# A change to a kernel

A Trainium2 kernel in Tile for eight cores. Each change is traced through the code before it is run; then its result is given, and at the end why.

## The inputs

From the reference program:

~~~python
D_MODEL = 2048
BATCH = 1
SEQ = 512
DEPTH = 1
DEC_BATCH = 1
DEC_SEQ = 256
PAST_LEN = 128
ATTN_HEADS = 16
ATTN_HEAD_DIM = 128
ATTN_WIDTH = ATTN_HEADS * ATTN_HEAD_DIM
DILATED_PATTERNS = ((128, 1), (512, 4), (2048, 16))
N_BUCKETS = 32
BUCKET_MAX_DIST = 1024
SSM_HEADS = 32
SSM_HEAD_DIM = 64
SSM_WIDTH = SSM_HEADS * SSM_HEAD_DIM
SSM_GROUPS = 4
SSM_HEADS_PER_GROUP = SSM_HEADS // SSM_GROUPS
SSM_STATE = 128
CONV_WIDTH = 5
CHUNK = 128
CONV_CH = SSM_WIDTH + 2 * SSM_GROUPS * SSM_STATE
MIX_WIDTH = ATTN_WIDTH + SSM_WIDTH
IN_COLS = 4 * ATTN_WIDTH + SSM_WIDTH + CONV_CH + 2 * SSM_HEADS
EPS = 1e-6
kernel_name = "hybrid_dilated_attn_ssd_encoder"
_drawn_inputs = setup_float32
def setup_float32(seed: int = 0) -> dict:
    key = jax.random.key(0)
    ks = jax.random.split(key, 16)
    f32 = jnp.float32
    dt0 = jnp.exp(jax.random.uniform(ks[8], (DEPTH, SSM_HEADS), f32) * (math.log(0.1) - math.log(0.001))
                  + math.log(0.001))
    dt1 = jnp.exp(jax.random.uniform(ks[9], (DEPTH, SSM_HEADS), f32) * (math.log(0.1) - math.log(0.001))
                  + math.log(0.001))
    return {
        "x_prompt": jax.random.normal(ks[0], (BATCH, SEQ, D_MODEL), f32),
        "x_sample": jax.random.normal(ks[1], (DEC_BATCH, DEC_SEQ, D_MODEL), f32),
        "pre_norm_g": 1.0 + 0.1 * jax.random.normal(ks[2], (DEPTH, D_MODEL), f32),
        "w_in": jax.random.normal(ks[3], (DEPTH, D_MODEL, IN_COLS), f32) * D_MODEL ** -0.5,
        "rel_bias_table": 0.5 * jax.random.normal(ks[4], (N_BUCKETS, ATTN_HEADS), f32),
        "attn_norm_g": 1.0 + 0.1 * jax.random.normal(ks[5], (DEPTH, ATTN_WIDTH), f32),
        "conv_w": jax.random.normal(ks[6], (DEPTH, CONV_WIDTH, CONV_CH), f32) * CONV_WIDTH ** -0.5,
        "conv_b": 0.02 * jax.random.normal(ks[7], (DEPTH, CONV_CH), f32),
        "dt_bias_fwd": dt0 + jnp.log(-jnp.expm1(-dt0)),
        "dt_bias_bwd": dt1 + jnp.log(-jnp.expm1(-dt1)),
        "a_log_fwd": jnp.log(jax.random.uniform(ks[10], (DEPTH, SSM_HEADS), f32, 1.0, 16.0)),
        "a_log_bwd": jnp.log(jax.random.uniform(ks[11], (DEPTH, SSM_HEADS), f32, 1.0, 16.0)),
        "d_skip": 1.0 + 0.1 * jax.random.normal(ks[12], (DEPTH, SSM_HEADS), f32),
        "ssm_norm_g": 1.0 + 0.1 * jax.random.normal(ks[13], (DEPTH, SSM_WIDTH), f32),
        "w_out": jax.random.normal(ks[14], (DEPTH, MIX_WIDTH, D_MODEL), f32) * MIX_WIDTH ** -0.5,
        "post_norm_g": 1.0 + 0.1 * jax.random.normal(ks[15], (DEPTH, D_MODEL), f32),
    }
def setup_float32(seed=0):
    import zlib
    import numpy as np
    out = dict(_drawn_inputs(seed))
    spreads = {}
    factors = {'conv_b': 2.956}
    for name, (base, spread) in spreads.items():
        noise = np.random.default_rng([zlib.crc32(name.encode()), seed]).standard_normal(out[name].shape)
        drawn = base * np.exp(spread * noise) if base else spread * noise
        out[name] = __import__('jax').numpy.asarray(drawn.astype(out[name].dtype))
    for name, factor in factors.items():
        out[name] = (out[name] * factor).astype(out[name].dtype)
    return out
def setup_inputs():
    return {k: jnp.asarray(v).astype(jnp.bfloat16) for k, v in setup_float32(0).items()}
~~~

## The kernel

This version passes the check below. Parts that the changes do not touch are left out, as marked.

~~~python
import contextlib
import math
import numpy as np
import ml_dtypes
import concourse.bass as bass
from concourse import mybir
BF = mybir.dt.bfloat16
F32 = mybir.dt.float32
AF = mybir.ActivationFunctionType
OP = mybir.AluOpType
AX = mybir.AxisListType
G8 = [list(range(8))]
# ... lines 13 to 37 left out
def _consts():
    i = np.arange(128)
    u, l = i[:, None], i[None, :]
    mats = np.stack([u == l, u <= l, u >= l, u > l, u < l, np.ones((128, 128), bool)], 1)
    mats = mats.astype(np.float32).astype(ml_dtypes.bfloat16)
# ... lines 43 to 58 left out
def _body(tc, nc, ins, outs):
    pid = nc.sync.partition_id()
    grp = nc.vector.snap(nc.vector.partition_id() // 2)
    mats_np, oneh_np = _consts()
    mats_d = nc.inline_tensor(mats_np, name="c_mats")
    oneh_d = nc.inline_tensor(oneh_np, name="c_onehot")
    scr = nc.dram_tensor("bias_scr", [2, 128, 1024], F32)
# ... lines 66 to 68 left out
    xp, xs_in = ins["x_prompt"], ins["x_sample"]
    sync, act, dve, pool, pe = nc.sync, nc.scalar, nc.vector, nc.gpsimd, nc.tensor
    with contextlib.ExitStack() as st:
        cp = st.enter_context(tc.sbuf_pool(name="const", bufs=1))
        wp = st.enter_context(tc.sbuf_pool(name="work", bufs=2))
        hp = st.enter_context(tc.sbuf_pool(name="hpool", bufs=1))
        pj = st.enter_context(tc.psum_pool(name="pj", bufs=3))
        ptr = st.enter_context(tc.psum_pool(name="ptr", bufs=2))
        pe_ = st.enter_context(tc.psum_pool(name="pe", bufs=2))
        py = st.enter_context(tc.psum_pool(name="py", bufs=1))
        wps_stack = contextlib.ExitStack()
        wps = wps_stack.enter_context(tc.sbuf_pool(name="ssmw", bufs=2))
        x96 = cp.tile([128, 2048], BF, name="x96", tag="b4a")[0:96, :]
        sync.dma_start(out=x96[0:64, :], in_=xp[0, bass.ds(pid * 64, 64), :])
        sync.dma_start(out=x96[64:96, :], in_=xs_in[0, bass.ds(pid * 32, 32), :])
        mats = cp.tile([128, 6, 128], BF, name="mats")
        ident = mats[:, 0, :]
# ... lines 86 to 88 left out
        act.dma_start(out=ident, in_=mats_d[:, 0, :])
        act.dma_start(out=prow[:], in_=ins["pre_norm_g"][0].rearrange("(k p) -> k p", p=128))
        warm = wps.tile([128, 512], BF, name="warm", bufs=1)
# ... lines 92 to 96 left out
        def w_tile(name):
            return cp.tile([128, 16, 264], BF, name=name, tag="w256", bufs=3)
        def load_w(name, off):
            t = w_tile(name)[:, :, 0:256]
            for h in range(2):
                sync.dma_start(out=t[:, h * 8:(h + 1) * 8, :], in_=wsrc[:, h * 8:(h + 1) * 8, bass.ds(off, 256)])
            return t
        bv = w_tile("bvt")[:].rearrange("p a b -> p (a b)")[:, 0:4096].bitcast(F32).rearrange("p (h c) -> p h c", h=2)
        w_xs = w_tile("w_xs")[:, :, 0:256]
        def load_bcxs(k0, k1):
            hs = slice(k0, k1)
            sync.dma_start(out=w_bc[:, hs, :], in_=wsrc[:, hs, bass.ds(pid * 128 + 12288, 128)])
            sync.dma_start(out=w_xs[:, hs, :], in_=wsrc[:, hs, bass.ds(pid * 256 + 10240, 256)])
        load_bcxs(0, 4)
        qrow = cp.tile([22, 128], BF, name="qrow")
        def load_rows():
            cw, cb = ins["conv_w"], ins["conv_b"]
            sync.dma_start(out=qrow[0:10, :], in_=cw[0, :, bass.ds(pid * 256, 256)])
            sync.dma_start(out=qrow[10:15, :], in_=cw[0, :, bass.ds(pid * 128 + 2048, 128)])
            sync.dma_start(out=qrow[15:17, :], in_=cb[:, bass.ds(pid * 256, 256)])
            sync.dma_start(out=qrow[17:18, :], in_=cb[:, bass.ds(pid * 128 + 2048, 128)])
            sync.dma_start(out=qrow[18:20, :], in_=ins["attn_norm_g"][0].rearrange("(k p) -> k p", p=128))
            sync.dma_start(out=qrow[20:22, :], in_=ins["ssm_norm_g"][0].rearrange("(k p) -> k p", p=128))
# ... lines 120 to 122 left out
        tz = wps.tile([128, 6, 256], BF, name="tz", bufs=1)
        u = [wps.tile([128, 776], BF, name=f"u{i}", bufs=1) for i in range(3)]
# ... lines 125 to 129 left out
        act.dma_start(out=tabb[0:32, :], in_=ins["rel_bias_table"][:, :])
        act.dma_start(out=oneh[:], in_=oneh_d[:])
        ones32 = cp.tile([96, 128], F32, name="ones32")
        pool.memset(ones32[:], 1.0)
        wps_ = py.tile([128, 512], F32, name="warmps", tag="y")
        def warm_pe(n, w=512):
            for _ in range(n):
                pe.matmul(wps_[:, 0:w], lhsT=warm[:, 128:256], rhs=warm[:, 0:w], start=True, stop=True)
        warm_pe(6)
        gpre = cp.tile([128, 16], BF, name="gpre")
# ... lines 140 to 146 stand in the diff
        hTs = [hp.tile([128, n, 8, 32], BF, name=f"hTs{c}", offset=k0 * 1536 + n * 1024) for c, (k0, n) in enumerate(CH)]
# ... lines 148 to 154 stand in the diff
                for k in range(nk):
                    pe.transpose(tp[:, k, 0:96], x96[:, (k0 + k) * 128:(k0 + k + 1) * 128], ident[0:96, 0:96])
                dve.tensor_tensor(out=hloc[:, k0:k0 + nk, :], in0=tp[:, 0:nk, 0:96],
                                  in1=gpre[:, k0:k0 + nk].unsqueeze(2).broadcast_to([128, nk, 96]), op=OP.mult)
                if c in (1, 2, 3):
                    k1 = CH[c + 1][0]
                    dve.tensor_copy(out=w_bc[0:1, k1:k1 + 1, 0:1], in_=hloc[0:1, k0:k0 + 1, 0:1])
                    dve.tensor_copy(out=w_xs[0:1, k1:k1 + 1, 0:1], in_=hloc[0:1, k0:k0 + 1, 0:1])
                    load_bcxs(k1, k1 + 4)
                r = cc.sems[c]
                n = cc.remote_dma_broadcast_einops(hTp[c][:], hloc[:, k0:k0 + nk, 0:64], remote_sem=r, repeat="R p k t -> S p k R t")
                n += cc.remote_dma_broadcast_einops(hTs[c][:], hloc[:, k0:k0 + nk, 64:96], remote_sem=r, repeat="R p k t -> S p k R t")
                incs.append(n)
            load_rows()
            ss = cp.tile([96, 2], F32, name="ssx")
            for j in range(2):
                act.activation(tz[0:96, 0:4, :].rearrange("p a b -> p (a b)"), x96[:, j * 1024:j * 1024 + 1024], AF.Square, accum_out=ss[:, j:j + 1])
            rx = cp.tile([96, 2], F32, name="rx")
            dve.tensor_tensor(out=rx[:, 0:1], in0=ss[:, 0:1], in1=ss[:, 1:2], op=OP.add)
            act.activation(rx[:, 0:1], rx[:, 0:1], AF.Sqrt, scale=1.0 / 2048, bias=mhalf[0:96, 24:25])
            dve.reciprocal(out=rx[:, 1:2], in_=rx[:, 0:1])
            rdiag = cp.tile([96, 96], F32, name="rdiag")
            dve.tensor_scalar(out=rdiag[:], in0=ident[0:96, 0:96], scalar1=rx[:, 1:2], scalar2=None, op0=OP.mult)
            def bias_mm(h):
                for i in range(2):
                    psv = ptr.tile([128, 512], F32, name="psv", tag="tp")
# ... lines 181 to 220 stand in the diff
            return hTs[where[k][0]][:, where[k][1]].rearrange("p r t -> p (r t)")
        def h_tok(k, t):
            if t < 4:
                return h_prompt(k)[:, t * 128:(t + 1) * 128]
            return h_sample(k)[:, (t - 4) * 128:(t - 3) * 128]
        cwf = cp.tile([128, 18], F32, name="cwf")
        gatt = cp.tile([128, 4], F32, name="gatt")
        gssm = gatt[:, 2:4]
        pa = [pj.tile([128, 512], F32, name="pa", tag="pj") for _ in range(3)]
# ... lines 230 to 232 left out
            return cwf[:, j:j + 1]
        def evac_u(i):
            for src, (o, n, r_) in zip((pa[i], pb[i]), rT):
                dve.tensor_tensor(out=u[i][:, o + 2 + 4 * (o > 0):o + 2 + 4 * (o > 0) + n], in0=src[:, 0:n], in1=r_, op=OP.mult)
        for c, (k0, nk) in enumerate(CH):
            for i, (w, j) in enumerate(((w_bc, 0), (w_xs, 0), (w_xs, 1))):
                for k in range(k0, k0 + nk):
# ... lines 240 to 257 stand in the diff
            act.activation(acc, u[i][:, 0:772], AF.Identity, scale=cw(i, 0), bias=cw(i, 5))
            yield
            for n in range(1, 5):
                p_ = prod[n % 2]
                act.activation(p_, u[i][:, n:n + 772], AF.Copy, scale=cw(i, n))
                pool.tensor_tensor(out=acc, in0=acc, in1=p_, op=OP.add)
                yield
            yield from conv_gate(acc, out)
        def conv_gate(acc, out):
            th = wps.tile([128, 772], F32, name="th", bufs=1)
            act.activation(th[:], acc, AF.Tanh)
            yield
            for o, a_, n in ((0, 0, 512), (512, 516, 256)):
                dve.scalar_tensor_tensor(out=out[:, o:o + n], in0=th[:, a_:a_ + n], scalar=1.0, in1=acc[:, a_:a_ + n],
                                         op0=OP.add, op1=OP.mult)
            yield
        def conv_steps(i, out):
            u_ = u[i]
            acc = wps.tile([128, 772], F32, name="acc", bufs=2)
            dve.tensor_scalar(out=acc[:], in0=u_[:, 0:772], scalar1=cw(i, 0), scalar2=cw(i, 5), op0=OP.mult, op1=OP.add)
            yield
            for n in range(1, 5):
                dve.scalar_tensor_tensor(out=acc[:], in0=u_[:, n:n + 772], scalar=cw(i, n), in1=acc[:], op0=OP.mult, op1=OP.add)
# ... lines 281 to 287 left out
        def zs_tile(t):
            ps = pj.tile([128, 512], F32, name="pz", tag="pj")
            for k in range(16):
                pe.matmul(ps[:, 0:264], lhsT=h_tok(k, t), rhs=w_zs[:, k, :], start=k == 0, stop=k == 15)
            act.activation(tz[:, t, :], ps[:, 0:256], AF.Tanh, scale=rn[:, 1, t:t + 1])
            act.activation(zg[:, t, :], ps[:, 0:256], AF.Copy, scale=rn[:, 1, t:t + 1])
            act.activation(dtr[:, t, :], ps[:, 256:264], AF.Copy, scale=rn[:, 0, t:t + 1])
        bc_loc = wps.tile([128, 768], BF, name="bc_loc", bufs=1)
        xsT = [wps.tile([128, 768], BF, name=f"xsT{j}", bufs=1) for j in range(2)]
        c0, c1, c2 = conv_steps(0, bc_loc), conv_steps(1, xsT[0]), conv_split(2, xsT[1])
        bc_all = cp.tile([128, 8, 768], BF, name="bc_all", tag="t12", bufs=2)
# ... lines 299 to 312 left out
        with tc.collective(replica_groups=G8, shared_outs=[bc_all[:]], sems=1) as cc:
            n = cc.remote_dma_broadcast_einops(bc_all[:], bc_loc[:], remote_sem=cc.sems[0], repeat="R p t -> S p R t")
            cc.wait_inc(cc.sems[0], n, acquire=[bc_all[:]])
# ... lines 316 to 325 left out
        sync.dma_start(out=gpost[:], in_=ins["post_norm_g"][0].partition_broadcast(128))
        w_v = load_w("w_v", pid * 256 + 4096)
        w_za = load_w("w_za", pid * 256 + 6144)
        mats32 = cp.tile([128, 6, 128], F32, name="mats32", tag="s2")
        pool.tensor_copy(out=mats32[:], in_=mats[:])
# ... lines 331 to 333 left out
        zga = cp.tile([128, 2, 768], BF, name="zga", tag="b4a")
        done = set()
        P_, S_ = (0, 512, h_prompt, 2), (512, 256, h_sample, 4)
        def proj_units(w, j, name, evac, parts=(P_, S_)):
            for o, n, rhs, step in parts:
                ps = pj.tile([128, 512], F32, name="pq", tag="pj")
# ... lines 340 to 349 left out
            done.add(name)
        def v_units(t):
            ps = pj.tile([128, 512], F32, name="pz", tag="pj")
            for k in range(16):
                pe.matmul(ps[:, 0:256], lhsT=h_tok(k, t), rhs=w_v[:, k, :], start=k == 0, stop=k == 15)
                if k % 4 == 3:
                    if k == 15:
                        act.activation(vn[:, t, :], ps[:, 0:256], AF.Copy, scale=rn[:, 0, t:t + 1])
                    yield 0.525
            done.add(("v", t))
        def za_evac(h):
            def f(ps, o, n):
                tza = wp.tile([128, 512], BF, name="tza", bufs=1)
                z1 = wp.tile([128, 512], F32, name="z1", bufs=1)
                dve.tensor_tensor(out=z1[:, 0:n], in0=ps[:, 0:n], in1=rT[o > 0][2], op=OP.mult)
                act.activation(tza[:, 0:n], z1[:, 0:n], AF.Tanh, scale=0.5)
                return lambda: dve.scalar_tensor_tensor(out=zga[:, h, o:o + n], in0=tza[:, 0:n], scalar=1.0, in1=z1[:, 0:n],
                                                        op0=OP.add, op1=OP.mult)
            return f
        def scaled(dst, h, c):
            def f(ps, o, n):
                dve.scalar_tensor_tensor(out=dst[:, h, o:o + n], in0=ps[:, 0:n], scalar=c, in1=rT[o > 0][2], op0=OP.mult, op1=OP.mult)
            return f
        def all_units():
            for h in range(2):
                yield from proj_units(w_q, h, ("q", h), scaled(qT, h, SC))
            for h in range(2):
                yield from proj_units(w_k, h, ("k", h), scaled(kT, h, 1.0))
            for t in (4, 5):
                yield from v_units(t)
            for h in range(2):
                yield from proj_units(w_za, h, ("zs", h), za_evac(h), (S_,))
            for t in range(4):
# ... lines 383 to 389 stand in the diff
            while us > 0.2:
                c = next(units, None)
                if c is None:
                    return
                us -= c
        def fill_until(name):
            while name not in done:
                if next(units, None) is None:
                    return
        dve.tensor_tensor(out=dtr[:], in0=dtr[:], in1=dtb[:].unsqueeze(1).broadcast_to([128, 6, 8]), op=OP.add)
# ... lines 400 to 403 left out
        act.activation(dabs[:], dabs[:], AF.Exp, scale=-1.0)
        act.activation(ea[:], alog[:], AF.Exp)
        act.activation(dabs[:], dabs[:], AF.Ln, bias=1.0)
        diagD = wps.tile([128, 2, 128], BF, name="diagD", bufs=1)
        for j in range(2):
            dve.tensor_tensor(out=diagD[:, j, :].rearrange("p (h c) -> p h c", h=2), in0=ident.rearrange("p (h c) -> p h c", h=2),
                              in1=dsk[:, 2 * j:2 * j + 2].unsqueeze(2).broadcast_to([128, 2, 64]), op=OP.mult)
        dt = cp.tile([128, 6, 8], F32, name="dt")
        dve.scalar_tensor_tensor(out=dt[:].rearrange("p t h -> p (t h)"), in0=dtrf, scalar=0.0, in1=dabs[:], op0=OP.max, op1=OP.add)
        adt = cp.tile([128, 2, 6, 4], F32, name="adt")
        for di in range(2):
            dve.scalar_tensor_tensor(out=adt[:, di], in0=dt[:, :, di * 4:di * 4 + 4], scalar=-1.0,
                                     in1=ea[:, di * 4:di * 4 + 4].unsqueeze(1).broadcast_to([128, 6, 4]), op0=OP.mult, op1=OP.mult)
        V = {}
        for t in range(6):
            for di in range(2):
                V[di, t] = wps.tile([128, 4, 128], BF, name=f"V{di}", bufs=4)
                if t < 4:
                    pool.tensor_tensor(out=V[di, t][:], in0=mats[:, 1 + di, :].unsqueeze(1).broadcast_to([128, 4, 128]),
                                       in1=adt[:, di, t, :].unsqueeze(2).broadcast_to([128, 4, 128]), op=OP.mult)
        fill(6.3)
        BCT = cp.tile([128, 2, 768], BF, name="BCT", tag="m0")
        BT, CT = BCT[:, 0, :], BCT[:, 1, :]
        dve.tensor_copy(out=BT, in_=bc_all[:, bass.ds(grp, 1), :].rearrange("p a t -> p (a t)"))
        dve.tensor_copy(out=CT, in_=bc_all[:, bass.ds(grp + 4, 1), :].rearrange("p a t -> p (a t)"))
# ... lines 429 to 432 left out
        Bn = wps.tile([128, 6, 128], BF, name="Bn", bufs=1)
        xn = wps.tile([128, 6, 256], BF, name="xn", bufs=1)
        def nat(t):
            tp = ptr.tile([128, 8, 128], BF, name="tp", tag="tp")
            pe.transpose(tp[:, 0, :], xsT[0][:, t * 128:(t + 1) * 128], ident)
            pe.transpose(tp[:, 1, :], xsT[1][:, t * 128:(t + 1) * 128], ident)
            pe.transpose(tp[:, 2, :], BT[:, t * 128:(t + 1) * 128], ident)
            dve.tensor_copy(out=xn[:, t, :], in_=tp[:, 0:2, :].rearrange("p a b -> p (a b)"))
            act.copy(Bn[:, t, :], tp[:, 2, :])
# ... lines 442 to 444 left out
        for i, (m, src) in enumerate(((1, adf), (3, adf), (2, adb), (4, adb), (5, adf), (5, adb))):
            pe.matmul(psc[:, i, :], lhsT=mats32[:, m, :], rhs=src, start=True, stop=True)
        eacd = cp.tile([128, 6, 6, 4], F32, name="eacd")
        act.activation(eacd[:].rearrange("p a t h -> p (a t h)"), psc[:].rearrange("p a b -> p (a b)"), AF.Exp)
        eac, cd = eacd[:, 0:4], eacd[:, 4:6]
        wst = cp.tile([128, 2, 6, 4], F32, name="wst")
        for di in range(2):
            dve.tensor_tensor(out=wst[:, di], in0=dt[:, :, di * 4:di * 4 + 4], in1=eac[:, 1 + 2 * di], op=OP.mult)
# ... lines 453 to 459 stand in the diff
            def weigh(c):
                xw = wps.tile([128, 256], BF, name="xw", bufs=6)
                dve.tensor_tensor(out=v4(xw[:]), in0=v4(xn[:, c, :]), in1=bch(wst[:, di, c, :]), op=OP.mult)
                return xw
            cur, xw = None, weigh(seq[0])
            yield
            for n, (a_, b_) in enumerate(zip(seq[:-1], seq[1:])):
# ... lines 467 to 470 left out
                pb16 = wps.tile([128, 256], BF, name=f"prev{di}_{b_}", bufs=1)
                if cur is None:
                    act.copy(pb16[:], pst)
                    if len(seq) > 2:
                        cur = wps.tile([128, 256], F32, name="cur", bufs=4)
                        dve.tensor_copy(out=cur[:], in_=pst)
                else:
                    nxt = wps.tile([128, 256], F32, name="cur", bufs=4)
                    dve.tensor_tensor(out=v4(nxt[:]), in0=v4(cur[:]), in1=bch(cd[:, di, a_, :]), op=OP.mult)
                    dve.tensor_tensor(out=nxt[:], in0=nxt[:], in1=pst, op=OP.add)
                    act.copy(pb16[:], nxt[:])
# ... lines 482 to 487 left out
        fill(1.05)
        while gens:
            for g_ in list(gens):
                if next(g_, 0) == 0:
                    gens.remove(g_)
                else:
                    fill(1.05)
# ... lines 495 to 498 left out
        def ssm_decay(t):
            pse = pe_.tile([128, 512], F32, name="pse", tag="e")
            pe.matmul(pse[:], lhsT=mats[:, 3, :], rhs=V[0, t][:].rearrange("p h l -> p (h l)"), start=True, stop=False)
            pe.matmul(pse[:], lhsT=mats[:, 4, :], rhs=V[1, t][:].rearrange("p h l -> p (h l)"), start=False, stop=True)
            if t + 4 < 6:
                for di in range(2):
                    pool.tensor_tensor(out=V[di, t + 4][:], in0=mats[:, 1 + di, :].unsqueeze(1).broadcast_to([128, 4, 128]),
                                       in1=adt[:, di, t + 4, :].unsqueeze(2).broadcast_to([128, 4, 128]), op=OP.mult)
# ... lines 507 to 510 left out
            for di in range(2):
                x_ = wps.tile([128, 256], BF, name=f"xf{di}")
                dve.tensor_tensor(out=v4(x_[:]), in0=v4(xn[:, t, :]), in1=bch(dt[:, t, di * 4:di * 4 + 4]), op=OP.mult)
                xfs[di, t] = x_
            cbs = []
            for di in range(2):
                cbm = wps.tile([128, 128], BF, name=f"cbm{di}")
                dve.tensor_tensor(out=cbm[:], in0=psb[:, 0:128], in1=mats[:, 1 + di, :], op=OP.mult)
                cbs.append(cbm)
            def masks():
                for di in range(2):
                    m_ = wps.tile([128, 4, 128], BF, name=f"Mt{di}")
                    dve.tensor_tensor(out=m_[:], in0=E_[:], in1=cbs[di][:].unsqueeze(1).broadcast_to([128, 4, 128]), op=OP.mult)
                    Mts[di, t] = m_
            return masks
        def ssm_out(t):
# ... lines 527 to 538 left out
            for di in dirs:
                yo = wps.tile([128, 256], F32, name=f"yo{di}")
                dve.tensor_tensor(out=v4(yo[:]), in0=v4(pso[:, di * 256:di * 256 + 256]), in1=bch(eac[:, 2 * di, t, :]), op=OP.mult)
                ys.append(yo)
            if len(ys) > 1:
                pool.tensor_tensor(out=ys[0][:], in0=ys[0][:], in1=ys[1][:], op=OP.add)
            def gate():
                yt = wps.tile([128, 256], F32, name="yt")
                dve.tensor_tensor(out=yt[:], in0=psy[:], in1=ys[0][:], op=OP.add)
                pool.tensor_tensor(out=yg[:, t, :], in0=yt[:], in1=zg[:, t, :], op=OP.mult)
                ysq = wps.tile([128, 256], BF, name="ysq")
                act.activation(ysq[:], yg[:, t, :], AF.Square, accum_out=sss[:, t:t + 1])
            return gate
        def ssm_trans(t):
            tp = ptr.tile([128, 8, 128], BF, name="tp", tag="tp")
            for j in range(2):
                pe.transpose(tp[:, j, :], yg[:, t, j * 128:(j + 1) * 128], ident)
# ... lines 556 to 562 stand in the diff
                gate = None
            fill(1.05)
            if masks:
                masks()
            if 1 <= t < 7:
                gate = ssm_out(t - 1)
                fill(1.05)
            if t >= 3:
                ssm_trans(t - 3)
        mixS_all = [cp.tile([128, 8, 768], BF, name=f"mixS_all{j}", tag="t12", bufs=2) for j in range(2)]
        sss_all = cp.tile([128, 8, 6], F32, name="sss_all")
        with tc.collective(replica_groups=G8, shared_outs=[sss_all[:]] + [t[:] for t in mixS_all], sems=3) as cc:
            parts = ((sss_all, sss[:]), (mixS_all[0], mixS[:, 0, :]), (mixS_all[1], mixS[:, 1, :]))
            ns = [cc.remote_dma_broadcast_einops(dst[:], src, remote_sem=cc.sems[j], repeat="R p t -> S p R t")
                  for j, (dst, src) in enumerate(parts)]
            for j, (dst, src) in enumerate(parts):
                cc.wait_inc(cc.sems[j], ns[j], acquire=[dst[:]])
        wps_stack.close()
        fp = st.enter_context(tc.sbuf_pool(name="fin", bufs=1))
# ... lines 582 to 588 left out
        def group_rms():
            sp = sss_all[:].rearrange("p (g two) t -> p g two t", two=2)
            dve.tensor_tensor(out=rg[:, 0], in0=sp[:, :, 0, :], in1=sp[:, :, 1, :], op=OP.add)
            dve.tensor_scalar(out=rg[:, 0], in0=rg[:, 0], scalar1=1.0 / 512, scalar2=EPS, op0=OP.mult, op1=OP.add)
            pool.tensor_tensor(out=rg[:, 1].rearrange("p g t -> p (g t)"), in0=rg[:, 0].rearrange("p g t -> p (g t)"),
                               in1=mhalf[:, 0:24], op=OP.pow)
        def out_ssm_units(t):
            tmp = fp.tile([128, 256], F32, name="tmp", tag="tmp", bufs=2)
            for g in range(4):
                ps = pj.tile([128, 512], F32, name="pz", tag="pj") if g % 2 == 0 else ptr.tile([128, 512], F32, name="pzt", tag="tp")
                o = ps[:, 0:256]
                for i in range(4):
                    R, j = 2 * g + i // 2, i % 2
                    pe.matmul(o, lhsT=mixS_all[j][:, R, t * 128:(t + 1) * 128], rhs=w_o[1][:, 2 * R + j, :], start=i == 0, stop=i == 3)
                r_ = rg[:, 1, g, t:t + 1]
                if g == 0:
                    act.activation(tmp[:], o, AF.Copy, scale=r_)
                else:
                    dve.scalar_tensor_tensor(out=osb[:, t, :] if g == 3 else tmp[:], in0=o, scalar=r_, in1=tmp[:],
                                             op0=OP.mult, op1=OP.add)
                yield 0.525
            done.add(("s", t))
        def out_ssm(t):
            for _ in out_ssm_units(t):
                pass
        PTp = [cp.tile([128, 4, 512], BF, name=f"PTp{h}") for h in range(2)]
        PTs = [cp.tile([128, 2, 256], BF, name=f"PTs{h}") for h in range(2)]
        def softmax(h, t):
# ... lines 617 to 619 left out
            sn = wp.tile([128, 512], F32, name="sn", bufs=3)
            nm = wp.tile([128, 3], F32, name="nm", bufs=4)
            o = 384 - 128 * it
            dve.tensor_tensor_reduce(out=sn[:, 0:nk], in0=pss[:, 0:nk], in1=TB[:, h, o:o + nk], scale=-1.0, scalar=3.0e38,
                                     op0=OP.add, op1=OP.min, accum_out=nm[:, 0:1])
            pr = wp.tile([128, 512], BF, name="pr", bufs=3)
            act.activation(pr[:, 0:nk], sn[:, 0:nk], AF.Exp, scale=-1.0, bias=nm[:, 0:1], accum_out=nm[:, 1:2])
            def normalize():
                dve.reciprocal(out=nm[:, 2:3], in_=nm[:, 1:2])
                dve.tensor_scalar(out=pr[:, 0:nk], in0=pr[:, 0:nk], scalar1=nm[:, 2:3], scalar2=None, op0=OP.mult)
            def transpose():
                tp = ptr.tile([128, 8, 128], BF, name="tp", tag="tp")
                for jt in range(nk // 128):
                    pe.transpose(tp[:, jt, :], pr[:, jt * 128:(jt + 1) * 128], ident)
                dst = PTp[h] if t < 4 else PTs[h]
                dve.tensor_copy(out=dst[:, :, it * 128:(it + 1) * 128], in_=tp[:, 0:nk // 128, :])
            return normalize, transpose
        gh = cp.tile([128, 2], F32, name="gh")
        dve.tensor_scalar(out=gh[:], in0=gatt[:, 0:2], scalar1=0.5, scalar2=None, op0=OP.mult)
        mixA = cp.tile([128, 2, 768], BF, name="mixA", tag="m0")
        osq = cp.tile([128, 2, 768], BF, name="osq")
        def pv_mm(h, smp):
            po = pj.tile([128, 512], F32, name="po", tag="pj")
# ... lines 643 to 646 left out
        def pv_gate(h, po, o, c, n):
            dve.scalar_tensor_tensor(out=mixA[:, h, o:o + n], in0=po[:, c:c + n], scalar=gh[:, h:h + 1], in1=zga[:, h, o:o + n],
                                     op0=OP.mult, op1=OP.mult)
# ... lines 650 to 655 left out
        def sumsq(t0, t1):
            psq = py.tile([128, 8], F32, name="psq", tag="y")
            for t in range(t0, t1):
                for h in range(2):
                    pe.matmul(psq[:, t:t + 1], lhsT=osq[:, h, t * 128:(t + 1) * 128], rhs=mats[:, 5, 0:1], start=h == 0, stop=h == 1)
            dve.tensor_copy(out=sso[:, t0:t1], in_=psq[:, t0:t1])
        def attn_rms(src, t0, t1):
            dve.tensor_reduce(out=ra[:, 0, t0:t1], in_=src[:].rearrange("p r t -> p t r"), axis=AX.X, op=OP.add)
            dve.tensor_scalar(out=ra[:, 0, t0:t1], in0=ra[:, 0, t0:t1], scalar1=1.0 / 2048, scalar2=EPS, op0=OP.mult, op1=OP.add)
            pool.tensor_tensor(out=ra[:, 1, t0:t1], in0=ra[:, 0, t0:t1], in1=mhalf[:, 0:t1 - t0], op=OP.pow)
        mA = [hp.tile([128, 8, 2, 256], BF, name=f"mixA_all{i}", offset=i * 8192) for i in range(2)]
        mA.append(fp.tile([128, 8, 2, 256], BF, name="mixA_all2"))
        fill_until(("k", 1))
        w_o = [None, load_wo(1)]
# ... lines 670 to 677 stand in the diff
                pend[0][0]()
            pend.append(softmax(h, t))
            if i == 6:
                fill_until(("zs", 1))
                attS = contextlib.ExitStack()
                cc = attS.enter_context(tc.collective(replica_groups=G8, shared_outs=[mA[2][:], sso_s[:]], sems=2, stream="att0"))
                pos = [pv_mm(h_, 1) for h_ in range(2)]
                for h_ in range(2):
                    pv_gate(h_, pos[h_], 512, 0, 256)
                for h_ in range(2):
                    pv_sq(h_, pos[h_], 512, 256)
                n0 = cc.remote_dma_broadcast_einops(mA[2][:], mixA[:, :, 512:768], remote_sem=cc.sems[0], repeat="R p j t -> S p R j t")
            if i == 7:
                sumsq(4, 6)
                n1 = cc.remote_dma_broadcast_einops(sso_s[:], sso[:, 4:6], remote_sem=cc.sems[1], repeat="R p t -> S p R t")
                cc.wait_inc(cc.sems[0], n0, acquire=[mA[2][:]])
# ... lines 694 to 700 stand in the diff
                pend.pop(0)[1]()
            if w_o[0] is None and ("v", 3) in done:
                w_o[0] = load_wo(0)
        pend[0][0]()
        fill(1.05)
        pend[1][0]()
        pend[0][1]()
        fill(1.05)
# ... lines 709 to 712 left out
        with tc.collective(replica_groups=G8, shared_outs=[mA[0][:], mA[1][:], sso_p[:]], sems=3, stream="att1") as cc:
            pos = [pv_mm(h, 0) for h in range(2)]
            ns = []
            for i in range(2):
                for h in range(2):
                    pv_gate(h, pos[h], i * 256, i * 256, 256)
                ns.append(cc.remote_dma_broadcast_einops(mA[i][:], mixA[:, :, i * 256:i * 256 + 256], remote_sem=cc.sems[i],
                                                         repeat="R p j t -> S p R j t"))
            for h in range(2):
                pv_sq(h, pos[h], 0, 512)
            fill_until(("s", 4))
            sumsq(0, 4)
            ns.append(cc.remote_dma_broadcast_einops(sso_p[:], sso[:, 0:4], remote_sem=cc.sems[2], repeat="R p t -> S p R t"))
# ... lines 726 to 744 stand in the diff
                m_, c = mA[t // 2], (t % 2) * 128
                for j in range(2):
                    for R in range(8):
                        pe.matmul(ps[:, 0:256], lhsT=m_[:, R, j, c:c + 128], rhs=w_o[0][:, 2 * R + j, :],
                                  start=R + j == 0, stop=R + j == 8)
                pre = fp.tile([128, 256], F32, name="pre", tag="pre", bufs=2)
# ... lines 751 to 761 stand in the diff
                    send(sa[t], sl[t][:], "c")
                elif t == 5:
                    send(ssm_, sls[:], "c")
                pg[t] = fp.tile([128, 256], F32, name="pg", tag="pg", bufs=2)
                dve.tensor_tensor(out=pg[t][:], in0=pre[:], in1=gpost[:], op=OP.mult)
            def rms(src, n=1):
                rf = fp.tile([128, 2, 2], F32, name="rf", tag="rf", bufs=3)
                dve.tensor_reduce(out=rf[:, 0, 0:n], in_=src, axis=AX.X, op=OP.add)
                act.activation(rf[:, 0, 0:n], rf[:, 0, 0:n], AF.Sqrt, scale=1.0 / 2048, bias=mhalf[:, 24:25])
                dve.reciprocal(out=rf[:, 1, 0:n], in_=rf[:, 0, 0:n])
                return rf[:, 1, :]
            def finish(t):
                fs = fp.tile([128, 256], BF, name="fs", tag="fs", bufs=2)
                r_ = rms(sa[t][:].rearrange("p r t -> p t r"))
                dve.scalar_tensor_tensor(out=fs[:], in0=pg[t][:], scalar=r_[:, 0:1], in1=xo[:, t, :], op0=OP.mult, op1=OP.add)
                send(fa[t], fs[:], "c")
                sync.dma_start(out=outs[0][0, t * 128:(t + 1) * 128, :], in_=fa[t][:].rearrange("p r c -> p (r c)"))
            def finish_sample():
                fs = fp.tile([128, 2, 256], BF, name="fss")
                r_ = rms(ssm_[:].rearrange("p r t -> p t r"), 2)
                for t in (4, 5):
                    dve.scalar_tensor_tensor(out=fs[:, t - 4, :], in0=pg[t][:], scalar=r_[:, t - 4:t - 3], in1=xo[:, t, :],
                                             op0=OP.mult, op1=OP.add)
# ... lines 785 to 802 stand in the diff
            fill(99)
# ... lines 804 to 816 stand in the diff
~~~

## The check

Each version is built for the chip and then run in the instruction-level simulator with its race detector on. The run must end, and the outputs must be finite and agree with the reference within bounds. A version can fail by a data race, a semaphore race, a deadlock, NaN or inf, wrong values, a read of memory that it has not written, or a refusal by the build. The simulator fills memory that was never written with NaN and refuses most reads of bytes that still belong to an earlier tile. Tile gives a tile its slot at its first write; tiles of one tag take their slots in the order in which the code first writes them, while other ready work may be reordered; a deadlock over slots is found when the kernel is built.

## Change 1, to the kernel above

~~~diff
--- before.py
+++ after.py
@@ -140,7 +140,6 @@
         tpg = ptr.tile([128, 8, 128], BF, name="tp", tag="tp")
         pe.transpose(tpg[:, 0, 0:16], prow[:], ident[0:16, 0:16])
         dve.tensor_copy(out=gpre[:], in_=tpg[:, 0, 0:16])
-        warm_pe(1)
         hloc = cp.tile([128, 16, 96], BF, name="hloc", tag="b3")
         CH = ((0, 2), (2, 2), (4, 4), (8, 4), (12, 4))
         hTp = [hp.tile([128, n, 8, 64], BF, name=f"hTp{c}", offset=k0 * 1536) for c, (k0, n) in enumerate(CH)]
@@ -148,7 +147,7 @@
         where = {k: (c, k - k0) for c, (k0, n) in enumerate(CH) for k in range(k0, k0 + n)}
         r_p = cp.tile([128, 8, 64], F32, name="r_p")
         r_s = cp.tile([128, 8, 32], F32, name="r_s")
-        with tc.collective(replica_groups=G8, shared_outs=[t[:] for t in hTp + hTs] + [r_p[:], r_s[:]], sems=len(CH) + 1) as cc:
+        with tc.collective(replica_groups=G8, shared_outs=[t[:] for t in hTp + hTs], sems=len(CH)) as cc:
             incs = []
             for c, (k0, nk) in enumerate(CH):
                 tp = ptr.tile([128, 8, 128], BF, name="tp", tag="tp")
@@ -181,40 +180,21 @@
                     pe.matmul(psv[:], lhsT=tabb[:, h:h + 1].broadcast_to([35, 128]), rhs=oneh[:, i * 512:(i + 1) * 512], start=True, stop=True)
                     act.copy(bv[:, h, i * 512:(i + 1) * 512], psv[:])
             bias_mm(0)
-            warm_pe(3)
-            bias_mm(1)
+            warm_pe(9)
             act.activation(wact[:, 0:1], wact[:, 1:2], AF.Exp)
-            psr = pj.tile([128, 512], F32, name="psr", tag="pj")
-            pe.matmul(psr[:, 0:96], lhsT=ones32[:], rhs=rdiag[:], start=True, stop=True)
             r_loc = cp.tile([128, 96], F32, name="r_loc")
-            dve.tensor_copy(out=r_loc[:], in_=psr[:, 0:96])
-            n = cc.remote_dma_broadcast_einops(r_p[:], r_loc[:, 0:64], remote_sem=cc.sems[-1], repeat="R p t -> S p R t")
-            n += cc.remote_dma_broadcast_einops(r_s[:], r_loc[:, 64:96], remote_sem=cc.sems[-1], repeat="R p t -> S p R t")
-            incs.append(n)
+            def row_norms():
+                psr = ptr.tile([128, 512], F32, name="psr", tag="tp")
+                pe.matmul(psr[:, 0:96], lhsT=ones32[:], rhs=rdiag[:], start=True, stop=True)
+                dve.tensor_copy(out=r_loc[:], in_=psr[:, 0:96])
             for c in range(len(CH)):
                 cc.wait_inc(cc.sems[c], incs[c], acquire=[hTp[c][:], hTs[c][:]])
-            cc.wait_inc(cc.sems[-1], n, acquire=[r_p[:], r_s[:]])
-        rT = ((0, 512, r_p[:].rearrange("p r t -> p (r t)")), (512, 256, r_s[:].rearrange("p r t -> p (r t)")))
         w_zs = w_tile("w_zs")
         dve.tensor_copy(out=w_zs[0:1, 0:1, 0:1], in_=hTs[2][0:1, 0, 0, 0:1])
         for h in range(2):
             sync.dma_start(out=w_zs[:, h * 8:(h + 1) * 8, 0:256], in_=wsrc[:, h * 8:(h + 1) * 8, bass.ds(pid * 256 + 8192, 256)])
         sync.dma_start(out=w_zs[:, :, 256:260], in_=wsrc[:, :, bass.ds(pid * 4 + 13312, 4)])
         sync.dma_start(out=w_zs[:, :, 260:264], in_=wsrc[:, :, bass.ds(pid * 4 + 13344, 4)])
-        for h in range(2):
-            sync.dma_start(out=scr[h], in_=bv[:, h, :])
-        sync.dma_start(out=mats[:, 1:6, :], in_=mats_d[:, 1:6, :])
-        dtb = cp.tile([128, 8], BF, name="dtb")
-        alog = cp.tile([128, 8], BF, name="alog")
-        dsk = cp.tile([128, 4], BF, name="dsk")
-        for dst, nm_ in ((dtb[:, 0:4], "dt_bias_fwd"), (dtb[:, 4:8], "dt_bias_bwd"), (alog[:, 0:4], "a_log_fwd"),
-                         (alog[:, 4:8], "a_log_bwd"), (dsk[:], "d_skip")):
-            sync.dma_start(out=dst, in_=ins[nm_][0].partition_broadcast(128))
-        w_q = load_w("w_q", pid * 256)
-        w_k = load_w("w_k", pid * 256 + 2048)
-        TB = cp.tile([128, 2, 896], F32, name="TB")
-        for h in range(2):
-            sync.dma_start(out=TB[:, h, :], in_=bass.AP(scr, h * 128 * 1024 + 127, [[1023, 128], [1, 896]]))
         def h_prompt(k):
             return hTp[where[k][0]][:, where[k][1]].rearrange("p r t -> p (r t)")
         def h_sample(k):
@@ -240,18 +220,39 @@
                     l = w[:, k, j * 128:(j + 1) * 128]
                     pe.matmul(pa[i][:], lhsT=l, rhs=h_prompt(k), start=k == 0, stop=k == 15)
                     pe.matmul(pb[i][:, 0:256], lhsT=l, rhs=h_sample(k), start=k == 0, stop=k == 15)
+                if c == 0 and i == 2:
+                    bias_mm(1)
+                    row_norms()
+                    with tc.collective(replica_groups=G8, shared_outs=[r_p[:], r_s[:]], sems=1, stream="rms") as cc:
+                        n = cc.remote_dma_broadcast_einops(r_p[:], r_loc[:, 0:64], remote_sem=cc.sems[0], repeat="R p t -> S p R t")
+                        n += cc.remote_dma_broadcast_einops(r_s[:], r_loc[:, 64:96], remote_sem=cc.sems[0], repeat="R p t -> S p R t")
+                        cc.wait_inc(cc.sems[0], n, acquire=[r_p[:], r_s[:]])
+                    rT = ((0, 512, r_p[:].rearrange("p r t -> p (r t)")), (512, 256, r_s[:].rearrange("p r t -> p (r t)")))
+                for h in range(2):
+                    sync.dma_start(out=scr[h], in_=bv[:, h, :])
+                sync.dma_start(out=mats[:, 1:6, :], in_=mats_d[:, 1:6, :])
+                dtb = cp.tile([128, 8], BF, name="dtb")
+                alog = cp.tile([128, 8], BF, name="alog")
+                dsk = cp.tile([128, 4], BF, name="dsk")
+                for dst, nm_ in ((dtb[:, 0:4], "dt_bias_fwd"), (dtb[:, 4:8], "dt_bias_bwd"), (alog[:, 0:4], "a_log_fwd"),
+                                 (alog[:, 4:8], "a_log_bwd"), (dsk[:], "d_skip")):
+                    sync.dma_start(out=dst, in_=ins[nm_][0].partition_broadcast(128))
+                w_q = load_w("w_q", pid * 256)
+                w_k = load_w("w_k", pid * 256 + 2048)
+                TB = cp.tile([128, 2, 896], F32, name="TB")
+                for h in range(2):
+                    sync.dma_start(out=TB[:, h, :], in_=bass.AP(scr, h * 128 * 1024 + 127, [[1023, 128], [1, 896]]))
                 if c == 3 and i == 0:
                     tpq = ptr.tile([128, 8, 128], BF, name="tp", tag="tp")
                     pe.transpose(tpq[:, 0, 0:22], qrow[:], ident[0:22, 0:22])
                     dve.tensor_scalar(out=cwf[:], in0=tpq[:, 0, 0:18], scalar1=0.5, scalar2=None, op0=OP.mult)
                     dve.tensor_copy(out=gatt[:], in_=tpq[:, 0, 18:22])
         rn = cp.tile([128, 2, 6], F32, name="rn")
-        psn = ptr.tile([128, 512], F32, name="psn", tag="tp")
+        rj = cp.tile([128, 128], F32, name="rj", tag="b4a")
         for t in range(6):
-            src = rT[0][2][0:1, t * 128:(t + 1) * 128] if t < 4 else rT[1][2][0:1, (t - 4) * 128:(t - 3) * 128]
-            pe.matmul(psn[:, t:t + 1], lhsT=src, rhs=ones32[0:1, 0:1], start=True, stop=True)
-        act.copy(rn[:, 0, :], psn[:, 0:6])
-        act.activation(rn[:, 1, :], psn[:, 0:6], AF.Copy, scale=0.5)
+            src = rT[0][2][:, t * 128:(t + 1) * 128] if t < 4 else rT[1][2][:, (t - 4) * 128:(t - 3) * 128]
+            dve.scalar_tensor_tensor(out=rj[:], in0=src, scalar=1.0, in1=ident, op0=OP.mult, op1=OP.mult, accum_out=rn[:, 0, t:t + 1])
+        dve.tensor_scalar(out=rn[:, 1, :], in0=rn[:, 0, :], scalar1=0.5, scalar2=None, op0=OP.mult)
         def conv_split(i, out):
             buf = cp.tile([128, 8, 768], BF, name="cbuf", tag="t12", bufs=2)[:].rearrange("p a b -> p (a b)").bitcast(F32)
             acc, prod = buf[:, 0:772], [buf[:, 772:1544], buf[:, 1544:2316]]
@@ -383,7 +384,7 @@
                 yield from v_units(t)
             for h in range(2):
                 yield from proj_units(w_za, h, ("z", h), za_evac(h), (P_,))
-            for t in (4, 5, 0):
+            for t in (4, 5, 0, 1):
                 yield from out_ssm_units(t)
         units = all_units()
         def fill(us):
@@ -453,7 +454,7 @@
         for t in range(6):
             nat(t)
             fill(0.525)
-        for t in range(6):
+        def zs_gate(t):
             dve.scalar_tensor_tensor(out=zg[:, t, :], in0=tz[:, t, :], scalar=1.0, in1=zg[:, t, :], op0=OP.add, op1=OP.mult)
         prev = {}
         def chain(di, seq):
@@ -556,7 +557,10 @@
             for j in range(2):
                 act.activation(mixS[:, j, t * 128:(t + 1) * 128], tp[:, j, :], AF.Copy, scale=gssm[:, j:j + 1])
         gate = None
+        zs_gate(0)
         for t in range(9):
+            if 1 <= t < 6:
+                zs_gate(t)
             masks = ssm_decay(t) if t < 6 else None
             if gate:
                 gate()
@@ -670,8 +674,10 @@
         xo = fp.tile([128, 6, 256], BF, name="xo")
         for o, n, src in ((0, 4, xp), (4, 2, xs_in)):
             sync.dma_start(out=xo[:, o:o + n, :], in_=src[0].rearrange("(t p) c -> p t c", p=128)[:, :, bass.ds(pid * 256, 256)])
-        xl = fp.tile([128, 8, 256], BF, name="xl")
-        sync.dma_start(out=xl[:].rearrange("p r c -> p (r c)"), in_=xp[0, 384:512, :])
+        xls = {}
+        for t in (2, 3):
+            xls[t] = fp.tile([128, 8, 256], BF, name=f"xl{t}")
+            sync.dma_start(out=xls[t][:].rearrange("p r c -> p (r c)"), in_=xp[0, t * 128:(t + 1) * 128, :])
         pend = []
         for i, (h, t) in enumerate([(h, t) for t in (4, 5, 0, 1, 2, 3) for h in range(2)]):
             if len(pend) > 1:
@@ -694,7 +700,7 @@
                 cc.wait_inc(cc.sems[1], n1, acquire=[sso_s[:]])
                 attS.close()
                 group_rms()
-            fill(1.05)
+            fill(1.05 if i < 5 else 1.575)
             if i == 11:
                 attn_rms(sso_s, 4, 6)
             if len(pend) > 2:
@@ -726,19 +732,19 @@
             for i, dst in enumerate(mA[0:2] + [sso_p]):
                 cc.wait_inc(cc.sems[i], ns[i], acquire=[dst[:]])
         fill_until(("s", 5))
-        fa = [fp.tile([128, 8, 256], BF, name=f"fa{t}") for t in range(3)]
-        fl = fp.tile([128, 8, 129], F32, name="fl")
+        fa = [fp.tile([128, 8, 256], BF, name=f"fa{t}") for t in range(2)]
+        fl = {t: fp.tile([128, 8, 129], F32, name=f"fl{t}") for t in (2, 3)}
         fsm = fp.tile([128, 8, 2, 256], BF, name="fsm")
-        sa = [fp.tile([128, 8, 1], F32, name=f"sa{t}") for t in range(3)]
+        sa = [fp.tile([128, 8, 1], F32, name=f"sa{t}") for t in range(2)]
         ssm_ = fp.tile([128, 8, 2], F32, name="ssm")
-        dsts = {id_: t for id_, t in enumerate(fa + [fl, fsm] + sa + [ssm_])}
+        dsts = {id_: t for id_, t in enumerate(fa + [fl[2], fl[3], fsm] + sa + [ssm_])}
         with tc.collective(replica_groups=G8, shared_outs=[f[:] for f in dsts.values()], sems=len(dsts), stream="fin") as cc:
             def send(dst, src, pat):
                 i_ = next(i_ for i_, t in dsts.items() if t is dst)
                 n_ = cc.remote_dma_broadcast_einops(dst[:], src, remote_sem=cc.sems[i_], repeat=f"R p {pat} -> S p R {pat}")
                 cc.wait_inc(cc.sems[i_], n_, acquire=[dst[:]])
             pg = {}
-            sl = {t: fp.tile([128, 1], F32, name=f"sl{t}") for t in range(3)}
+            sl = {t: fp.tile([128, 1], F32, name=f"sl{t}") for t in range(2)}
             sls = fp.tile([128, 2], F32, name="sls")
             def out_attn(t):
                 ps = pe_.tile([128, 512], F32, name="pzo", tag="e")
@@ -751,11 +757,11 @@
                 dve.scalar_tensor_tensor(out=pre[:], in0=ps[:, 0:256], scalar=ra[:, 1, t:t + 1], in1=osb[:, t, :],
                                          op0=OP.mult, op1=OP.add)
                 psq_ = fp.tile([128, 256], BF, name="presq", tag="presq")
-                if t == 3:
-                    sb = fp.tile([128, 129], F32, name="sb")
+                if t in fl:
+                    sb = fp.tile([128, 129], F32, name="sb", tag="sb", bufs=2)
                     act.activation(psq_[:], pre[:], AF.Square, accum_out=sb[:, 128:129])
                     dve.tensor_tensor(out=sb[:, 0:128].bitcast(BF), in0=pre[:], in1=gpost[:], op=OP.mult)
-                    send(fl, sb[:], "c")
+                    send(fl[t], sb[:], "c")
                     return
                 act.activation(psq_[:], pre[:], AF.Square, accum_out=sl[t][:] if t < 4 else sls[:, t - 4:t - 3])
                 if t < 4:
@@ -785,18 +791,18 @@
                 send(fsm, fs[:], "t c")
                 for t in range(2):
                     sync.dma_start(out=outs[1][0, t * 128:(t + 1) * 128, :].rearrange("p (r c) -> p r c", r=8), in_=fsm[:, :, t, :])
-            def finish_last():
-                r_ = rms(fl[:, :, 128])[:, 0:1]
-                fb = fl[:].bitcast(BF)
-                sc = fp.tile([128, 4, 256], BF, name="sc")
-                dst = outs[0][0, 384:512, :]
+            def finish_all(t):
+                r_ = rms(fl[t][:, :, 128:129].rearrange("p r t -> p t r"))[:, 0:1]
+                fb, xl = fl[t][:].bitcast(BF), xls[t]
+                sc = fp.tile([128, 5, 256], BF, name="sc", tag="sc", bufs=2)
+                dst = outs[0][0, t * 128:(t + 1) * 128, :]
                 act.activation(sc[:, 0:2], fb[:, 2:4, 0:256], AF.Copy, scale=r_)
                 dve.scalar_tensor_tensor(out=xl[:, 0:2, :], in0=fb[:, 0:2, 0:256], scalar=r_, in1=xl[:, 0:2, :], op0=OP.mult, op1=OP.add)
-                act.activation(sc[:, 2:4], fb[:, 6:8, 0:256], AF.Copy, scale=r_)
+                act.activation(sc[:, 2:5], fb[:, 5:8, 0:256], AF.Copy, scale=r_)
                 dve.tensor_tensor(out=xl[:, 2:4, :], in0=sc[:, 0:2], in1=xl[:, 2:4, :], op=OP.add)
                 sync.dma_start(out=dst[:, 0:1024], in_=xl[:, 0:4, :].rearrange("p r c -> p (r c)"))
-                dve.scalar_tensor_tensor(out=xl[:, 4:6, :], in0=fb[:, 4:6, 0:256], scalar=r_, in1=xl[:, 4:6, :], op0=OP.mult, op1=OP.add)
-                dve.tensor_tensor(out=xl[:, 6:8, :], in0=sc[:, 2:4], in1=xl[:, 6:8, :], op=OP.add)
+                dve.scalar_tensor_tensor(out=xl[:, 4:5, :], in0=fb[:, 4:5, 0:256], scalar=r_, in1=xl[:, 4:5, :], op0=OP.mult, op1=OP.add)
+                dve.tensor_tensor(out=xl[:, 5:8, :], in0=sc[:, 2:5], in1=xl[:, 5:8, :], op=OP.add)
                 sync.dma_start(out=dst[:, 1024:2048], in_=xl[:, 4:8, :].rearrange("p r c -> p (r c)"))
             out_attn(4)
             out_attn(5)
@@ -804,13 +810,12 @@
             attn_rms(sso_p, 0, 4)
             finish_sample()
             out_attn(0)
-            out_ssm(1)
+            out_ssm(2)
+            out_attn(1)
             finish(0)
-            out_attn(1)
-            out_ssm(2)
+            out_ssm(3)
             finish(1)
             out_attn(2)
-            out_ssm(3)
-            finish(2)
             out_attn(3)
-            finish_last()
+            finish_all(2)
+            finish_all(3)
~~~

### Trace

1. Hunks in order.
 - h1: drops one `warm_pe(1)` (PSUM tag "y").
 - h2: takes `r_p`, `r_s` and one semaphore out of the first collective.
 - h3: `warm_pe(9)` replaces 3; `bias_mm(1)` is deferred; `psr` moves from tag "pj" to ptr "tp" inside `row_norms`; removes the straight-line loads of `scr`, `mats[:, 1:6]`, `dtb`, `alog`, `dsk`, `w_q`, `w_k`, `TB`.
 - h4: puts these into the (c, i) loop, with a new collective "rms"; `rn` is now built with `rj` (tag b4a) on VectorE.
 - h5: `out_ssm_units` for t=1 joins the units.
 - h6, h7: `zs_gate` becomes per tile.
 - h8: `xl` becomes `xls[2]`, `xls[3]`.
 - h9: larger fills.
 - h10 to h13: two fused final tiles, `fl[2]` and `fl[3]`, with `finish_all`; `sc` becomes [128,5,256] with two buffers; the tail is reordered.

2. First collective. `cc.sems` has 5 entries, and `r = cc.sems[c]` runs c=0..4. The `cc.sems[-1]` sends and the wait on `r_p, r_s` both went, so no leftover increment meets `sems[4]`. The count matches.

3. `row_norms`. `rdiag` and `ones32` are written earlier; `psr` is 512 fp32, which is one bank, and is copied out by VectorE to `r_loc` before both sends. Its ptr slot follows `psv` tiles that `act.copy` evacuates. `rT` is bound at c=0, i=2, and `evac_u` is only a definition above the loop, so no printed use precedes the binding. This closes.

4. Which level do the moved loads stand at? `if c == 0 and i == 2:` is indented 16 columns, and its body (`bias_mm(1)`, `row_norms()`, the `with`, `rT = ...`) 20. The next line, `for h in range(2):` with `sync.dma_start(out=scr[h], in_=bv[:, h, :])`, is back at 16, like `sync.dma_start(out=mats[:, 1:6, :]...`, `w_q = load_w(...)` and `TB = ...`. So the block is not under the condition. It runs on every trip: 5 values of c times 3 of i, 15 times.

5. Trips by hand. Before the loop only `bias_mm(0)` has been called, whose `act.copy(bv[:, h, i * 512:(i + 1) * 512], psv[:])` fills h=0, columns 0..1023.
 - Trip 1 (c=0, i=0): the condition is false. `scr[0]` reads `bv[:, 0, :]`, which is written. `scr[1]` reads `bv[:, 1, :]`, 128 partitions by 1024 fp32, bytes 4096..8191 of the tile's 8192-byte `bv` view.
 - Trip 2 (0, 1): the same.
 - Trip 3 (0, 2): `bias_mm(1)` writes h=1, then `scr[1]` is read properly.
 - Trips 4 to 15 read written bytes.

6. Could another line have written `bv[:, 1, :]` before trip 1? The printed writers of `bv` are the `act.copy` in `bias_mm` only; `bv` is a view of a fresh `w_tile("bvt")`. In the earlier version both halves were filled before the `scr` loop. Now h=1 has no printed writer at that point. Left-out lines before the loop are not guessed at.

7. Could the scheduler run `bias_mm(1)` first and rescue the read? Tile records the trip-1 DMA as a reader before the trip-3 copy, so the write-after-read edge makes the copy wait for the DMA. The unwritten read stands on every schedule. Trip 1's `TB` DMA then also reads back `scr[1]` filled from it.

8. Does the value survive? Trip 15's `scr` and `TB` are loaded from complete `bv`, and softmax uses the last `TB`, so the end values would be right. The fault is the read itself, not an output.

9. Does the repetition deadlock the build over tag "w256" (bufs=3)? `w_xs`, `bvt`, `w_zs` hold the three slots. `w_q` of trip 1 needs a slot; `bvt` is released only after its last accessor, the `scr` DMA of trip 15; `w_xs` after the c=4 matmuls. Neither of those depends on `w_q` by data: `scr` writes wait on `TB` reads, and `TB`, `dtb`, `alog`, `dsk` (bufs=1) free after their own DMAs. As other ready work may be reordered past the blocked `w_q`, there is a way out. If the builder kept SP order strictly, the trip-1 `w_q` DMA would wait on later SP DMAs and close a cycle; this is a real alternative but not shown.

10. `rn`. Every partition of `r_p` holds all tokens, because `ones32` broadcasts the diagonal. Product with `ident` and a sum gives token t*128+p on partition p. `rj` is 512 bytes in tag b4a, after `x96` (last read in the squares) and before `zga`. Operands are SBUF, all starting at partition 0, so the quadrant hazard the Trainium skill describes for two VectorE inputs does not arise.

11. `zs_gate`. `zs_gate(t)` runs at trip t; `gate` for t is made at trip t+1 and called at t+2. `zg` is scaled before its read.

12. Tail. `dsts` has 2+3+2+1 = 8 entries, and `sems=len(dsts)`. `fb[:, 5:8]` is 3 rows into `sc[:, 2:5]`; 0:2, 2:4, 4:5, 5:8 cover all 8 rows. `fl` of 129 fp32 gives 258 bf16 columns, sum at fp32 column 128. `pg` (bufs=2): 4 and 5 end in `finish_sample`, then 0 and 1 are live together. Units produce s4, s5, s0, s1, and `out_ssm(2)`, `out_ssm(3)` precede their `out_attn`. The pool grows by some 7.7 KiB (`xl` +4096, `fl` +4128, `fa` -4096, `sc` +3072, `sb` +516); the total cannot be formed from printed lines.

13. Weighing. The `scr[1]` DMA of trips 1 and 2 reads half a tile before its writer in trip 3, certain on any schedule. The slot cycle of step 9 would be met earlier, at the build, but only under strict SP order. The forecast is a refusal for reading memory never written.

Verdict before the run: it reads memory that it has not written, or goes out of bounds (chance of passing: 5 in 100).

### Result

The version deadlocked.

~~~text
concourse.bass_interp.DeadlockException: Deadlock detected!
Tile psr_349 (needed by I-350, InstMatmult from kernel.py::188) is waiting for a slot of tag 'tp' of pool 'ptr' (bufs=2); all of that tag's slots are held by psv_343, psv_346.
Tile w_q_306 (needed by I-307, InstDMACopy from kernel.py::102) is waiting for a slot of tag 'w256' of pool 'const' (bufs=3); all of that tag's slots are held by bvt_139, w_xs_140, w_zs_277.
If the tiles on a line above must be live at the same time, raise bufs= for their tag or give some of them another tag.
Core 0, ins I-308, InstDMACopy from kernel.py::102 deadlocked waiting for instruction I-307, InstDMACopy from kernel.py::102 to start in instruction I-308
Core 0, ins I-310, InstDMACopy from kernel.py::102 deadlocked waiting for instruction I-308, InstDMACopy from kernel.py::102 to start in instruction I-310
Core 0, ins I-313, InstDMACopy from kernel.py::244 deadlocked waiting for instruction I-311, InstDMACopy from kernel.py::102 to start in instruction I-313
Core 0, ins I-314, InstDMACopy from kernel.py::244 deadlocked waiting for instruction I-313, InstDMACopy from kernel.py::244 to start in instruction I-314
Core 0, ins I-319, InstDMACopy from kernel.py::232 deadlocked waiting for instruction I-313, InstDMACopy from kernel.py::244 to complete in instruction I-319
Core 0, ins I-319, InstDMACopy from kernel.py::232 deadlocked waiting for instruction I-314, InstDMACopy from kernel.py::244 to start in instruction I-319
Core 0, ins I-320, InstDMACopy from kernel.py::232 deadlocked waiting for instruction I-314, InstDMACopy from kernels/tile_ow
~~~

## Trying a fix

Steps 4 and 9 found this: trip 1's w_q_306 waits for tag 'w256', while bvt_139 is still needed by scr DMAs queued behind it (I-313, I-314). Likely bias_mm(1)'s copies wait on those DMAs too, so psv_343 and psv_346 block psr_349. The message is cut.

~~~diff
--- before.py
+++ after.py
@@ -229,18 +229,18 @@
                         cc.wait_inc(cc.sems[0], n, acquire=[r_p[:], r_s[:]])
                     rT = ((0, 512, r_p[:].rearrange("p r t -> p (r t)")), (512, 256, r_s[:].rearrange("p r t -> p (r t)")))
-                for h in range(2):
-                    sync.dma_start(out=scr[h], in_=bv[:, h, :])
-                sync.dma_start(out=mats[:, 1:6, :], in_=mats_d[:, 1:6, :])
-                dtb = cp.tile([128, 8], BF, name="dtb")
-                alog = cp.tile([128, 8], BF, name="alog")
-                dsk = cp.tile([128, 4], BF, name="dsk")
-                for dst, nm_ in ((dtb[:, 0:4], "dt_bias_fwd"), (dtb[:, 4:8], "dt_bias_bwd"), (alog[:, 0:4], "a_log_fwd"),
-                                 (alog[:, 4:8], "a_log_bwd"), (dsk[:], "d_skip")):
-                    sync.dma_start(out=dst, in_=ins[nm_][0].partition_broadcast(128))
-                w_q = load_w("w_q", pid * 256)
-                w_k = load_w("w_k", pid * 256 + 2048)
-                TB = cp.tile([128, 2, 896], F32, name="TB")
-                for h in range(2):
-                    sync.dma_start(out=TB[:, h, :], in_=bass.AP(scr, h * 128 * 1024 + 127, [[1023, 128], [1, 896]]))
+                    for h in range(2):
+                        sync.dma_start(out=scr[h], in_=bv[:, h, :])
+                    sync.dma_start(out=mats[:, 1:6, :], in_=mats_d[:, 1:6, :])
+                    dtb = cp.tile([128, 8], BF, name="dtb")
+                    alog = cp.tile([128, 8], BF, name="alog")
+                    dsk = cp.tile([128, 4], BF, name="dsk")
+                    for dst, nm_ in ((dtb[:, 0:4], "dt_bias_fwd"), (dtb[:, 4:8], "dt_bias_bwd"), (alog[:, 0:4], "a_log_fwd"),
+                                     (alog[:, 4:8], "a_log_bwd"), (dsk[:], "d_skip")):
+                        sync.dma_start(out=dst, in_=ins[nm_][0].partition_broadcast(128))
+                    w_q = load_w("w_q", pid * 256)
+                    w_k = load_w("w_k", pid * 256 + 2048)
+                    TB = cp.tile([128, 2, 896], F32, name="TB")
+                    for h in range(2):
+                        sync.dma_start(out=TB[:, h, :], in_=bass.AP(scr, h * 128 * 1024 + 127, [[1023, 128], [1, 896]]))
                 if c == 3 and i == 0:
                     tpq = ptr.tile([128, 8, 128], BF, name="tp", tag="tp")
~~~

The loads now run once, after bias_mm(1) has filled bv's second half. The two scr DMAs free bvt for w_q, and w_k waits only for w_xs, whose remaining matmuls need no later SP load. This also closes the unwritten read of step 5. Risks left are some 7.7 KiB more in the final pool, the larger fills reaching out_ssm_units before group_rms, and uses in left-out lines. None is shown to fail, so a pass is likely. Chance of passing: 84 in 100.

The patched version passed the check.

The run confirms that issuing the block once, after `bias_mm(1)`, clears the deadlock; the patched version was not run on a chip. The patch cures the fault and gives up no part of the change. The try's "scr DMAs queued behind it (I-313, I-314)" is false: both come from line 244, the `TB` load; the `scr` copies that the message names are I-319 and I-320, line 232, those of trip 2. The forecast's "7.7 KiB" is 7716 bytes, about 7.5 KiB.

## Why change 1 failed

The deciding rule is that where the DMAs issued by `sync` start in order, as they do here under `tc.manual_schedule()`, one that waits for a slot holds back every later one, also the copy whose end would free that slot. It comes from the message's chain of starts. The slot of `w_xs` would serve `w_q` too, but its remaining matmuls stand in the code after the one into `psr`, on the same engine. `psr` waits for the `psv` tiles, whose copies must wait for `scr[1]` reads queued behind `w_q`. The cut message shows `psr` waiting; the rest of this second link is inferred from the code. Before the change these loads stood ahead of the loop and ran once, with both `scr` copies before `w_q`.

On a chip. The build stops while the instructions are being ordered, so no program exists and nothing reaches a chip.

The trace in hindsight. Step 9 went wrong. It found the cycle, then set it aside: "As other ready work may be reordered past the blocked `w_q`, there is a way out." That later DMAs of the same `sync` queue could start past a blocked one was assumed, not checked. Step 13 then ranked the unwritten `scr[1]` read above a fault that the build meets earlier.

Of the two tags that the message names, step 9 looked at one only. Step 3 went wrong on the other: it let `psr` follow the `psv` tiles "that `act.copy` evacuates" and wrote "This closes", without asking whether that copy could run. Step 7 had the kind of edge that stops it, the copy's wait for an earlier `scr[1]` read, but only for trip 1's, which stands ahead of `w_q`; it did not see trip 2's, queued behind `w_q`, or carry the wait to `ptr`.

Step 12 gives the growth as 7.7 KiB; its own figures sum to 7716 bytes, about 7.5 KiB.

The unwritten read of `bv[:, 1, :]` on trips 1 and 2 follows from the printed lines, but no run showed it, as the build stopped first. The patched version does not have it, because its copies follow `bias_mm(1)`.

To carry over. When a load block moves into a loop, check its indentation against the guard and count its trips. If a repeated DMA reads a tile whose slot another load on the same queue waits for, test the cycle with that queue starting in order.
